# A change to a kernel

A Trainium2 kernel in raw Bass. Each change is traced through the code before it is run; then its result is given, and at the end why.

## The inputs

From the reference program:

~~~python
D_MODEL = 1024
BATCH = 1
SEQ = 512
DEPTH = 1
GRID_W = 64
CTX_LEN = 256
NA_HEADS = 8
NA_HEAD_DIM = 64
NA_WIDTH = NA_HEADS * NA_HEAD_DIM
NA_KH = 8
NA_KW = 16
NA_QB_W = 16
NA_KB_W = NA_QB_W + NA_KW
NA_NCB = GRID_W // NA_QB_W
HG_HEADS = 4
HG_DK = 128
HG_WIDTH = HG_HEADS * HG_DK
HG_CHUNK = 64
MIX_WIDTH = NA_WIDTH + HG_WIDTH
IN_COLS = 3 * NA_WIDTH + 5 * HG_WIDTH
PEER_HEADS = 8
PEER_NKEYS = 128
PEER_EXPERTS = PEER_NKEYS * PEER_NKEYS
PEER_TOPK = 16
PEER_DQ = 256
PEER_BLOCK = 128
N_MOD = 6
EPS = 1e-6
DEPTH_2 = 2
N_MEM = 256
HEAD_DIM = 64
N_MEM_HEADS = 4
MEM_WIDTH = N_MEM_HEADS * HEAD_DIM
CONV_WIDTH = D_MODEL - MEM_WIDTH
CONV_K = 3
N_Q_HEADS = CONV_WIDTH // HEAD_DIM
N_KV_HEADS = 4
GROUP = N_Q_HEADS // N_KV_HEADS
Q_WIDTH = N_Q_HEADS * HEAD_DIM
KV_WIDTH = N_KV_HEADS * HEAD_DIM
A_PROJ = 3 * CONV_WIDTH + MEM_WIDTH
B_PROJ = Q_WIDTH + MEM_WIDTH
WINDOW = 128
BLOCK = 128
REL_BUCKETS = 32
REL_MAX_DIST = 128
N_A = DEPTH_2 // 2
N_B = DEPTH_2 - N_A
def setup_inputs(seed=0):
    out = dict(first_inputs(seed))
    for name, value in second_inputs(seed + 1).items():
        if name != "x":
            out[name + "_2"] = value
    return out
def setup_inputs(seed=0):
    import zlib
    import numpy as np
    out = dict(_drawn_inputs(seed))
    spreads = {}
    factors = {'b_mod': 3.397,
     'norm1': 3.205,
     'na_rpb': 8.0,
     'hg_lb': 3.259,
     'hg_norm': 4.134,
     'kv_norm_2': 6.553,
     'b_sinks_2': 8.0,
     'mem_norm_2': 8.0}
    for name, (base, spread) in spreads.items():
        noise = np.random.default_rng([zlib.crc32(name.encode()), seed]).standard_normal(out[name].shape)
        drawn = base * np.exp(spread * noise) if base else spread * noise
        out[name] = jnp.asarray(drawn.astype(out[name].dtype))
    for name, factor in factors.items():
        out[name] = (out[name] * factor).astype(out[name].dtype)
    return out
~~~

## The kernel

This version passes the check below. Parts that the changes do not touch are left out, as marked.

~~~python
from contextlib import ExitStack
import math
import numpy as np
import concourse.bass as bass
from concourse import mybir
from concourse.alu_op_type import AluOpType as ALU
ACT = mybir.ActivationFunctionType
AX = mybir.AxisListType
F32 = mybir.dt.float32
F32R = mybir.dt.float32r
U32 = mybir.dt.uint32
ds = bass.ds
P = 128
D, T, L, MEM = 1024, 512, 256, 256
KC = D // P
TT, LT = T // P, L // P
# ... lines 17 to 26 left out
PE_H, NKEYS, TOPK = 8, 128, 16
# ... lines 28 to 39 left out
SMALL_AT = [(sum(SMALL_WIDTHS[:n]), w) for n, w in enumerate(SMALL_WIDTHS)]
SMALL = sum(SMALL_WIDTHS)
def bucket_starts():
    half = BUCKETS // 2
# ... lines 44 to 56 left out
        self.before, self.per, self.turn, self.done = self.done, per, i * per + self.done, 0
# ... lines 58 to 60 left out
def program(nc, io, out):
# ... lines 62 to 73 left out
    ps = whole.enter_context(nc.psum_tensor("ps", [P, 8, 512], F32))
    const = sb("const", [P, SMALL])
    ident, ones, vA, vB, sinks, pick, eps = [const[:, at:at + n] for at, n in SMALL_AT]
# ... lines 77 to 94 left out
        sp.nop(nofuse=True)
# ... lines 96 to 117 left out
        sp.nop(nofuse=True)
# ... lines 119 to 142 left out
    def product(pe, parts, u, t, bank, hi, lo, n=KC, chunk_in=None):
# ... lines 144 to 222 left out
    with front:
# ... lines 224 to 233 left out
        def three_pass(pe, bank, u, hi, lo, arrived=None):
# ... lines 235 to 244 left out
        with ExitStack() as local:
# ... lines 246 to 310 left out
            with nc.Block() as block:
# ... lines 312 to 349 left out
                def _(pe):
# ... lines 351 to 406 left out
                    def weigh(n):
                        r, b = n // BLOCKS, n % BLOCKS
                        if b == 0:
                            pe.wait_ge(staged, turn_of[r, VT2] + 1)
                            if r:
                                pe.wait_ge(pair_out, r)
                        pe.wait_ge(pT_ready, 2 * n + 2)
                        for t in range(KEYS // P):
                            tile = 2 * b + t if t < 2 else 2 * BLOCKS + t - 2
                            for h in range(2):
                                hp = slice(DH * h, DH * h + DH)
                                mm = pe.matmul(ps[hp, 6, b * P:(b + 1) * P], v[:, r % 2, tile, hp], pT[:, n % 2, h, t * P:(t + 1) * P],
                                               start=t == 0, stop=t == KEYS // P - 1)
                        mm.then_inc(weighed, 1)
# ... lines 421 to 567 left out
                def _(dve):
# ... lines 569 to 572 left out
                    def low(k):
                        src, hi, lo = chunk(k)
# ... lines 575 to 604 left out
                    for a in range(2):
                        last = dve.tensor_tensor(mod[:, 0:2 * KC, a], ps[:, 7, 0:4 * M_FIRST].rearrange("p (m a) -> p m a", a=2)[:, :, a],
# ... lines 607 to 609 left out
                    for a in range(2):
                        last = dve.scalar_tensor_tensor(gain1[:, :, a], mod[:, KC:2 * KC, a], 1.0, vA[:, ROWS_A["norm1"]:ROWS_A["norm1"] + KC], ALU.add, ALU.mult)
# ... lines 612 to 632 left out
        with ExitStack() as local:
# ... lines 634 to 678 left out
            GROUPS = (range(0, 4), range(4, LEVELS))
            def place(n):
                return n % 3, n // 3
            def halves(x, n, d):
                half = CH >> (n + 1)
                y = x.rearrange("p (b e j) -> p b e j", e=2, j=half)
                lo, hi = y[:, :, 0, :], y[:, :, 1, :]
# ... lines 686 to 689 left out
            with nc.Block() as block:
# ... lines 691 to 898 left out
                def _(dve):
# ... lines 900 to 922 left out
                    def cut_args(i, d, g):
                        for l in GROUPS[g]:
# ... lines 925 to 930 left out
                            last = dve.tensor_tensor(ok, wide, bk, ALU.subtract)
                        last.then_inc(args, 1)
                    def cut_parts(i, d, g):
                        dve.wait_ge(exps, 8 * i + 4 * d + 3 + g)
                        for l in GROUPS[g]:
                            half = CH >> (l + 1)
                            lo, hi = 0, half
# ... lines 938 to 940 left out
                            last = dve.tensor_tensor(x, x, both(q_key, l, q_at, k0 + k_at), ALU.mult)
# ... lines 942 to 1026 left out
    def residual_block(name, n, tiles, pieces, gate, prefetched=SPLIT, again=None):
        per, turns_ = SPLIT, n // SPLIT
        with ExitStack() as local:
            parts = split_buffers(local, name)
            sqr = sb(f"{name}_sqr", [P, 2, T], on=local)
            with nc.Block() as block:
# ... lines 1033 to 1066 left out
                def _(dve):
                    def add(u, i):
                        projected(dve, u, i)
                        x = xT[:, ds(i * per + u, 1), :].rearrange("p a t -> p (a t)")
                        if gate is None:
                            dve.tensor_tensor(x, ps[:, u, :], x, ALU.add).then_inc(evacuated[u], 1)
                        else:
                            dve.scalar_tensor_tensor(x, ps[:, u, :], gate(i * per + u), x, ALU.mult, ALU.add).then_inc(evacuated[u], 1)
# ... lines 1075 to 1088 left out
    class Memory:
# ... lines 1090 to 1093 left out
        def load(self, sp):
            sp.dma_start(xT[:, :, :], io["x"].rearrange("p (k t) -> p k t", t=T)).then_inc(self.x_in, 16)
            sp.dma_start(memT[:, :, :], io["mem"].rearrange("p (k t) -> p k t", t=MEM)).then_inc(self.mem_in, 16)
        def square(self, act):
            act.wait_ge(self.mem_in, 16)
            for g in range(4):
                act.activation(self.sq[:, g, :], memT[:, 2 * g:2 * g + 2, :].rearrange("p k n -> p (k n)"), ACT.Square).then_inc(self.squared, 1)
# ... lines 1101 to 1124 left out
    RING = 14
    HK = PE_H * TOPK
    GROUPS = 4
    PER = P // GROUPS
    ROUND = PER // 8
    ROUNDS, TOKENS = PER // ROUND, GROUPS * ROUND
    PITCH = PER - ROUND
    ring = sb("pe_ring", [P, RING, D], on=local)
    htok = sb("pe_htok", [P, TT, D], on=local)
    spot = sb("pe_spot", [P, 2, GROUPS, (ROUND + 1) * PER - ROUND], on=local)
    idx = sb("pe_idx", [P, TT, HK], U32, on=local)
    idxf = sb("pe_idxf", [P, 2, HK], on=local)
    vidx = sb("pe_vidx", [P, 2, P], U32, on=local)
    g = sb("pe_g", [P, TT, HK], on=local)
    dots = sb("pe_dots", [P, 2, HK], on=local)
    wgt = sb("pe_wgt", [P, 2, HK], on=local)
    PAIR = 2
    soft = sb("pe_soft", [P, PAIR, TOPK], on=local)
    total = sb("pe_total", [P, PAIR], on=local)
    iota16 = sb("pe_iota16", [P, TOPK], on=local)
    HT = T // 2
    work = sb("la_work", [P, 10 * HT], on=local)
# ... lines 1147 to 1153 stand in the diff
        return nc.alloc_sbuf_tensor_at(name, shape, dt, offset=where[holder] + 4 * at)
    qT = within("la_w_hi", "pe_qT", 0, [P, 2, T])
    keysT = within("la_w_hi", "pe_keysT", 2 * T, [P, 2, 2, NKEYS])
    cand = within("la_w_hi", "pe_cand", 3 * T, [P, PAIR, TOPK, TOPK])
    match = within("la_w_hi", "pe_match", 4 * T, [P, 2, PAIR * TOPK, TOPK])
    top, itopf, placef = [within("la_w_hi", f"pe_{x}", 6 * T + n * 64, [P, 2, PAIR, TOPK]) for n, x in enumerate(("top", "itopf", "placef"))]
    itop, place = [within("la_w_hi", f"pe_{x}", 6 * T + n * 64, [P, 2, PAIR, TOPK], U32) for n, x in ((3, "itop"), (4, "place"))]
    picked = within("la_w_hi", "pe_picked", 6 * T + 5 * 64, [P, 2, PAIR * TOPK])
# ... lines 1162 to 1183 left out
    land = [sem(f"pe_land{k}") for k in range(RING)]
    keys_in, q_ready, scored, s_ready, h_turned, h_left, mem_left, iota_in = (sem("pe_keys_in"), sem("pe_q_ready"), sem("pe_scored"), sem("pe_s_ready"),
                                                                      sem("pe_h_turned"), sem("pe_h_left"), sem("pe_mem_left"), sem("pe_iota_in"))
    soft_arg, soft_exp, idx_ready, pe_v, vidx_turned, vidx_ready = (sem("pe_soft_arg"), sem("pe_soft_exp"), sem("pe_idx_ready"), sem("pe_chain"),
                                                              sem("pe_vidx_turned"), sem("pe_vidx_ready"))
    dot_done, gelu_done, wgt_done, wgt_turned, spot_ready, v_used = (sem("pe_dot_done"), sem("pe_gelu_done"), sem("pe_wgt_done"), sem("pe_wgt_turned"),
                                                               sem("pe_spot_ready"), sem("pe_v_used"))
    y_out, y_turned, y_added, y_squared, y_summed = sem("pe_y_out"), sem("pe_y_turned"), sem("pe_y_added"), sem("pe_y_squared"), sem("pe_y_summed")
# ... lines 1192 to 1203 left out
    UNIT_U = 2 * TOPK
    GROUPS_U, GROUP_U, GROUP_V = 7, 8, 10
    EARLY, HEAD = GROUPS_U * GROUP_U, 12
    AHEAD, STEP, LAG = 14, 3, 5
    TURN_AT, SUM_AT, SQUARES_AT = (108, 84), (16, 32), 60
    def gathers():
        v_next = P - 4 * (UNIT_U // 2 + 12)
# ... lines 1211 to 1223 left out
        v_next = P - GROUPS_U * (GROUP_U + GROUP_V)
        for j in range(v_next):
            yield "v", 1, j
        for j in range(EARLY):
            yield "u", 2, j
            yield "v", 1, v_next
            v_next += 1
            if j % GROUP_U == GROUP_U - 1:
                for k in range(v_next, v_next + GROUP_V):
                    yield "v", 1, k
                v_next += GROUP_V
        for j in range(EARLY, P):
# ... lines 1236 to 1263 stand in the diff
        def __init__(self, *lines):
            self.tick, self.lines = 0, [[next(steps), steps] for steps in lines]
        def until(self, at):
            while self.lines:
# ... lines 1268 to 1282 left out
    for at, group in enumerate(FF_GROUPS):
# ... lines 1284 to 1295 left out
    UNIT_SHARE = 2.5
# ... lines 1297 to 1299 left out
        at = n % PRODUCTS
# ... lines 1301 to 1310 left out
    for at in range(PRODUCTS):
        BANK.append(4 + at % BANKS)
    for at in range(PRODUCTS):
# ... lines 1314 to 1339 left out
    def units_of(p, block_):
        mem = [(True, pr, tt) for pr in range(PAIRS) for tt in range(2)]
        return mem if block_ == 0 else mem + [(False, i, tt) for i in range(SWA_H // 2) for tt in range(2)]
# ... lines 1343 to 1351 left out
    with nc.Block() as block:
        @block.sync
        def _(sp):
            def load_keys(h):
                if h >= 2:
                    sp.wait_ge(scored, h - 1)
                sp.dma_start(keysT[:, h % 2, :, :], io["keys"][h * P:(h + 1) * P, :].rearrange("p (s k) -> p s k", s=2)).then_inc(keys_in, 16)
            load_keys(0)
            sp.dma_start(iota16[:, :], io["const_iota16"]).then_inc(iota_in, 16)
# ... lines 1361 to 1391 left out
            for p in range(2):
# ... lines 1393 to 1403 left out
                for j in range(KC):
                    tile(n, io["a_out"], j * P)
                    n += 1
# ... lines 1407 to 1414 stand in the diff
                    tile(n, io["b_q"] if kind == "q" else io["w_kv"], (i + 2 * (kind == "v")) * P)
                    n += 1
                if p == 0:
                    sp.wait_ge(st_used, AT_KV)
                    sp.nop(nofuse=True)
                    sp.dma_start(biases[0][:, :, :], io["swa_bias"].rearrange("p (h n) -> p h n", h=SWA_H)).then_inc(bias_in, 16)
# ... lines 1421 to 1427 left out
        @block.gpsimd
        def _(pool):
# ... lines 1430 to 1439 stand in the diff
                    if j % TOPK == 0:
# ... lines 1441 to 1449 stand in the diff
                    pool.nop(nofuse=True)
                    at = token(j)
                    pool.indirect_dma_start(ring[:, n % RING, :], None, io["v"], bass.IndirectOffsetOnAxis(vidx[:, t % 2, at:at + 1], 0)).then_inc(land[n % RING], 16)
        @block.tensor
        def _(pe):
            def route(h):
# ... lines 1456 to 1466 left out
                for side in range(2):
                    pe.wait_ge(q_ready, 2 * h + side + 1)
                    for t in range(TT):
                        mm = pe.matmul(ps[:, 6 + side, t * P:(t + 1) * P], qT[:, side, t * P:(t + 1) * P], keysT[:, h % 2, side, :], start=True, stop=True)
                mm.then_inc(scored, 1)
            def turn_indices(t):
# ... lines 1473 to 1479 stand in the diff
                if t:
                    pe.wait_ge(spot_ready, ROUNDS * t)
# ... lines 1482 to 1521 stand in the diff
                mm.then_inc(y_summed, 1)
# ... lines 1523 to 1538 stand in the diff
                    pe.wait_ge(st_free[BANK[n]], FREED[n])
            def part(n, i, k, hi, lo, first, last):
                pe.matmul(slot(n), parts_hi[:, n % SPLIT, i, :], hi[:, k, :], start=first, stop=False)
                pe.matmul(slot(n), parts_hi[:, n % SPLIT, i, :], lo[:, k, :], start=False, stop=False)
                return pe.matmul(slot(n), w_lo[:, n % RAW, i, :], hi[:, k, :], start=False, stop=last)
            def product(n, hi, lo, chunks=range(KC), arrived=None):
# ... lines 1545 to 1550 left out
            def opening(n, hi, lo, beside, arrived, order=None, chunks=range(KC), held=None):
# ... lines 1552 to 1561 left out
                for u in range(BANKS):
                    if u in begun:
                        part(n + u, order[-1], chunks[order[-1]], hi, lo, False, True).then_inc(st_used, 1)
# ... lines 1565 to 1571 left out
                pe.matmul(ps[:, 7, 0:HT], ones[:, :], sqr[:, k % SQR, :], start=k == 0, stop=k == KC - 1).then_inc(ss_added, 1)
            def all_free(n, banks):
# ... lines 1574 to 1580 stand in the diff
                    mem, i, tt = units[u]
                    if u >= 2:
# ... lines 1583 to 1625 left out
                for s in range(len(units) + 3):
                    if s < len(units):
# ... lines 1628 to 1643 stand in the diff
                for c in range(2):
                    evacuated_(pe, n + c)
                    for tt in range(2):
                        mm = pe.transpose(ps[:, 7, (2 * c + tt) * P:(2 * c + tt + 1) * P], v_raws[p][:, c, tt * P:(tt + 1) * P], ident[:, :])
# ... lines 1648 to 1680 left out
            def half(p, beside):
                n = p * PRODUCTS
                if p:
                    pe.wait_ge(y_added, 2 * TT)
# ... lines 1685 to 1687 left out
                steps = attention(p, 0, n)
# ... lines 1689 to 1703 left out
                steps, first = attention(p, 1, n), True
                for i, (kind, _) in enumerate(QKV[p]):
                    if i >= BANKS:
# ... lines 1707 to 1709 left out
                        else:
                            product(n + i, b_hi, b_lo, arrived=(lambda at: pe.wait_ge(b_lo_in, b_chunks(p, 2) + at + 1)) if first else None)
                            first = False
# ... lines 1713 to 1740 left out
            pe.wait_ge(h_left, TT)
            for n in range(len(mem_tiles)):
                u, bank = n % 4, ps[:, n // 2, n % 2 * MEM:(n % 2 + 1) * MEM]
# ... lines 1744 to 1756 left out
            for t in range(2):
                turn_weights(t)
                for j in range(P):
                    sum_v(t, j)
                    if t and j in SUM_AT:
                        turn_sum(0, SUM_AT.index(j))
                    if j == TURN_AT[t]:
# ... lines 1764 to 1769 stand in the diff
            beside = Beside(sums_beside(), turns_beside())
            half(0, beside)
# ... lines 1772 to 1774 left out
        def _(act):
            link = Chain(act, la_a)
            def route(h):
# ... lines 1778 to 1783 left out
                for side in range(2):
                    for t in range(TT):
                        last = act.activation(s_of[t][:, h, side, :], ps[:, 6 + side, t * P:(t + 1) * P], ACT.Copy)
                last.then_inc(s_ready, 1)
            def exps(t, u):
# ... lines 1789 to 1799 stand in the diff
                    act.wait_ge(v_used, t * P + (r - 1) * TOKENS)
                if r == ROUNDS - 1 and t < 2:
                    act.wait_ge(vidx_ready, t + 2)
                act.activation(spot[:, r % 2, :, PITCH:PITCH + (PER + 1) * (ROUND - 1) + 1:PER + 1],
                               ps[:, 3, HT + P:2 * HT].rearrange("p (g i) -> p g i", g=GROUPS)[:, :, r * ROUND:(r + 1) * ROUND], ACT.Copy).then_inc(spot_ready, 1)
            def leave(t):
                act.wait_ge(v_used, (t + 1) * P)
                if t:
                    act.wait_ge(y_summed, t)
# ... lines 1809 to 1833 stand in the diff
                    return
# ... lines 1835 to 1837 left out
                else:
                    routed(act, TT - 1, PE_H - 1)
                nk = chunks_of(n)
                act.activation(parts_hi[:, n % SPLIT, 0:nk, :], raw(n, nk), ACT.Copy).then_inc(st_hi, 1)
            def root(p, norm):
                cols = slice(p * HT, (p + 1) * HT)
                bank, e = (ps[:, 3, 0:HT], 0) if norm < 0 else (ps[:, 7, 0:HT], 1)
                if norm < 0:
                    act.wait_ge(y_summed, 2 * p + 2)
# ... lines 1847 to 1851 left out
                act.activation(rstd[:, cols], rstd[:, cols], ACT.Exp, scale=-0.5).then_inc(rooted, 1)
            def chunk_out(p, norm, k, gain_at):
# ... lines 1854 to 1856 left out
                    act.activation(h_hi[:, k, :], x, ACT.Copy, scale=vB[:, gain_at + k:gain_at + k + 1]).then_inc(h_hi_in, 1)
# ... lines 1858 to 1864 stand in the diff
                    mem, i, tt = units[u]
                    act.wait_ge(at_logits, base + u + 1)
                    lo = blocks_of(p, units[u])[0] * P
                    if mem and u >= 3:
                        act.wait_ge(at_turned, base + u - 2)
                    for b in range(2):
                        if not mem:
                            h = i // GROUP * 2 * GROUP + b * GROUP + i % GROUP
                            act.activation(es[:, u % 3, b:b + 1], sinks[:, h:h + 1], ACT.Exp, bias=nmx[:, u % 3, b:b + 1])
                        src = score_bank(p, u)[:, b * HT:(b + 1) * HT] if mem else s_att[:, u % 3, b, lo:HT]
                        last = act.activation(s_att[:, u % 3, b, lo:HT], src, ACT.Exp, bias=nmx[:, u % 3, b:b + 1], accum_out=den[:, u % 3, b:b + 1])
                    last.then_inc(at_exps, 1)
                def turned_out(u):
                    act.wait_ge(at_turned, base + u + 1)
                    if u >= 2:
                        act.wait_ge(at_weighed, base + u - 1)
                    first = blocks_of(p, units[u])[0]
                    act.activation(pT[:, u % 2, :].rearrange("p (b m n) -> p b (m n)", b=2, m=2)[:, :, first * P:],
                                   turn_bank(p, units, u).rearrange("p (b n) -> p b n", b=2)[:, :, first * P:], ACT.Copy).then_inc(at_pT, 1)
                def out_hi(u):
                    mem, i, tt = units[u]
                    act.wait_ge(at_weighed, base + u + 1)
                    act.activation(b_hi[:, i + CT if mem else i, :], out_bank, ACT.Copy).then_inc(b_hi_in, 1)
                for s in range(len(units) + 3):
                    if 2 <= s < len(units) + 2:
# ... lines 1890 to 1903 stand in the diff
                    if kind == "in":
# ... lines 1905 to 1933 left out
            def half(p, beside):
# ... lines 1935 to 1947 left out
                steps = attention(p, 0)
# ... lines 1949 to 1974 left out
                steps = attention(p, 1)
# ... lines 1976 to 1999 left out
            for t in range(TT):
                act.wait_ge(h_turned, t + 1)
                act.activation(htok[:, t, :], ps[:, 2 * (t % 2):2 * (t % 2) + 2, :].rearrange("p b n -> p (b n)"), ACT.Copy).then_inc(h_left, 1)
# ... lines 2003 to 2052 left out
        def _(dve):
# ... lines 2054 to 2093 left out
            def experts(t, u, heads):
                n = len(heads)
                cols = slice(heads[0] * TOPK, (heads[-1] + 1) * TOPK)
# ... lines 2097 to 2099 left out
                for side in range(2):
                    last = dve.tensor_tensor(match[:, side, 0:n * TOPK, :], placef[:, side, 0:n, :].rearrange("p t k -> p (t k)").unsqueeze(2).broadcast_to([P, n * TOPK, TOPK]),
                                             iota16[:, :].unsqueeze(1).broadcast_to([P, n * TOPK, TOPK]), ALU.is_equal)
                link(last)
                for side in range(2):
                    m4 = match[:, side, 0:n * TOPK, :].rearrange("p (t k) a -> p t k a", t=n)
                    last = dve.tensor_tensor(m4, m4, itopf[:, side, 0:n, :].unsqueeze(2).broadcast_to([P, n, TOPK, TOPK]), ALU.mult)
                link(last)
# ... lines 2108 to 2120 stand in the diff
                link(dve.tensor_tensor(g[:, t, cols].rearrange("p (t k) -> p t k", t=n), soft[:, 0:n, :], total[:, 0:n].unsqueeze(2).broadcast_to([P, n, TOPK]), ALU.mult))
            def choose(t, u):
# ... lines 2123 to 2125 left out
            def dot(t, j):
                n = TURN["u", t, j]
                dve.wait_ge(land[n % RING], 16 * (n // RING + 1))
                dve.tensor_tensor_reduce(ring[:, n % RING, :], ring[:, n % RING, :], htok[:, t, :], 1.0, 0.0, ALU.mult, ALU.add, dots[:, t % 2, j:j + 1]).then_inc(dot_done, 1)
            def token_indices(t):
                dve.wait_ge(vidx_turned, t + 1)
# ... lines 2132 to 2151 stand in the diff
                    kk = half * (KC // 2) + k
                    x = xT[:, kk, t * P:(t + 1) * P]
                    last = dve.scalar_tensor_tensor(x, ps[:, sum_bank(t, half), k * P:(k + 1) * P], mod[:, 5 * KC + kk, 0:1], x, ALU.mult, ALU.add)
                last.then_inc(y_added, 1)
            def dots_beside():
                for j in range(EARLY + HEAD, HK):
                    yield used_at("u", 2, j)
                    dot(2, j)
# ... lines 2160 to 2180 stand in the diff
                    return
                nk = chunks_of(n)
# ... lines 2183 to 2194 left out
                    dve.scalar_tensor_tensor(dst, slot(n), by, r, ALU.mult, ALU.mult).then_inc(freed(n), 1)
            def add_x(p, n, k):
# ... lines 2197 to 2203 stand in the diff
                    mem, i, tt = units[u]
                    dve.wait_ge(at_scored, base + u + 1)
                    if u >= 3:
                        dve.wait_ge(at_turned, base + u - 2)
                    lo = blocks_of(p, units[u])[0] * P
                    bank = score_bank(p, u).rearrange("p (b n) -> p b n", b=2)
                    if mem:
                        late(dve.tensor_reduce(mx[:, u % 3, :], bank, AX.X, ALU.max))
                    else:
                        if block_ and u == 2 * PAIRS:
                            dve.wait_ge(bias_in, 16 * (p + 1))
                        dve.nop(nofuse=True)
                        for b in range(2):
                            h = i // GROUP * 2 * GROUP + b * GROUP + i % GROUP
                            last = dve.tensor_tensor_reduce(s_att[:, u % 3, b, lo:HT], bank[:, b, lo:HT], bias[:, h, lo:HT], 1.0, sinks[:, h:h + 1],
                                                            ALU.add, ALU.max, mx[:, u % 3, b:b + 1])
                        late(last)
                    dve.tensor_scalar(nmx[:, u % 3, :], mx[:, u % 3, :], -1.0, None, ALU.mult).then_inc(at_logits, 1)
                def probs(u):
                    mem = units[u][0]
                    lo = blocks_of(p, units[u])[0] * P
                    dve.wait_ge(at_exps, base + u + 1)
                    if not mem:
                        late(dve.tensor_tensor(den[:, u % 3, :], den[:, u % 3, :], es[:, u % 3, :], ALU.add))
                    late(dve.reciprocal(rden[:, u % 3, :], den[:, u % 3, :]))
                    s = s_att[:, u % 3, :, lo:HT]
                    dve.tensor_tensor(s, s, rden[:, u % 3, :].unsqueeze(2).broadcast_to([P, 2, HT - lo]), ALU.mult).then_inc(at_probs, 1)
                def out_lo(u):
                    mem, i, tt = units[u]
                    c = i + CT if mem else i
                    dve.wait_ge(b_hi_in, out_chunk(p, block_, c) + 1)
                    dve.tensor_tensor(b_lo[:, c, :], out_bank, b_hi[:, c, :].bitcast(F32), ALU.subtract).then_inc(b_lo_in, 1)
                for s in range(len(units) + 3):
                    if s >= 4 and s % 2 == 0:
# ... lines 2238 to 2251 stand in the diff
                def hidden_lo(f):
                    dve.wait_ge(b_hi_in, b + f + 1)
# ... lines 2254 to 2294 left out
            def half(p, beside):
                n = p * PRODUCTS
# ... lines 2297 to 2305 stand in the diff
                    for u in range(SPLIT):
                        split_lo(u)
# ... lines 2308 to 2325 left out
                steps = attention(p, 0)
# ... lines 2327 to 2364 left out
                steps = attention(p, 1)
# ... lines 2366 to 2395 left out
            dve.wait_ge(h_left, TT)
# ... lines 2397 to 2430 left out
        half = CH >> (n + 1)
# ... lines 2432 to 2442 left out
def tiled(w, n=P):
    rows, cols = w.shape
    return w.reshape(rows // P, P, cols // n, n).transpose(2, 1, 0, 3).reshape(cols // n * P, rows // P * n)
def na_bias_table(rpb):
# ... lines 2447 to 2449 left out
    at = []
    for b in (0, 1, NA_NB - 1):
        q_col, k_col = b * NA_QB + col, NA_KC0[b] + j
        first = np.clip(q_col - NA_KW // 2, 0, GRID_W - NA_KW)
# ... lines 2454 to 2456 left out
    at = np.asarray(at).reshape(3, NA_H // 2, 2, P, NA_KH * 2 * NA_KW).transpose(1, 3, 2, 0, 4)
# ... lines 2458 to 2464 left out
    at = np.stack([np.where(inside, bucket * SWA_H + h, rel.size) for h in range(SWA_H)], 1)
# ... lines 2466 to 2494 left out
def kernel(**inputs):
# ... lines 2496 to 2498 left out
    arrays, io = {}, {}
    for name, a in layout(inputs).items():
        arrays[f"in_{name}"] = a
        io[name] = nc.dram_tensor(f"in_{name}", a.shape, mybir.dt.from_np(a.dtype), kind="ExternalInput").ap()
# ... lines 2503 to 2506 left out
~~~

## The check

Each version is built for the chip and then run in the instruction-level simulator with its race detector on. The run must end, and the outputs must be finite and agree with the reference within bounds. A version can fail by a data race, a semaphore race, a deadlock, NaN or inf, wrong values, a read of memory that it has not written, or a refusal by the build. The simulator fills memory that was never written with NaN and refuses most reads of bytes that still belong to an earlier tile. The race detector takes semaphore waits and drains, with what follows from them, as order. Queue order serves between TensorE's matmuls and transposes, except in the row-tile case below; on another engine it does not order a compute instruction's write after an earlier compute instruction's read, whatever the distance. It also counts as data races, when nothing orders them, two engines on one PSUM bank and 32-partition quadrant, reads included; two matmuls from different row tiles of one tiling mode into one bank and quadrant; and two Pool instructions in which different Q7 cores both read or both write the same 16 partitions, the cores being counted from each operand's start partition. A wait on an engine's compute instruction covers its earlier compute instructions. Most reads of SBUF or PSUM bytes last written under another tensor's name are refused, padding included.

## Change 1, to the kernel above

~~~diff
--- before.py
+++ after.py
@@ -1147,7 +1147,7 @@
     flat = lambda x: x.rearrange("p a n -> p (a n)")
     s_of = [x.rearrange("p (h s n) -> p h s n", h=PE_H, s=2) for x in
             (work[:, 0:2 * D], flat(yT[:, 0:4, :]), flat(yT[:, 4:8, :]), wring[:, 4 * D:6 * D])]
-    ytok, y_part = htok[:, 0, :], [htok[:, 2, :], htok[:, 3, :]]
+    ytok = htok[:, 0, :]
     RAW, BANKS = 5, 3
     parts_hi = sb("la_w_hi", [P, SPLIT, KC, P], F32R, on=local)
     def within(holder, name, at, shape, dt=F32):
@@ -1236,28 +1236,26 @@
             yield "u", 2, j
         for j in range(AHEAD):
             yield "u", 3, j
-        v_next = 0
-        for k in range(AHEAD, 2 * P):
-            while v_next < P and 8 * v_next <= 5 * (k - AHEAD):
-                yield "v", 2, v_next
-                v_next += 1
-            if k < P:
-                yield "u", 3, k
-            else:
-                yield "w", 3, k - P
+        for j in range(P):
+            yield "v", 2, j
+            if j + AHEAD < P:
+                yield "u", 3, j + AHEAD
+        for j in range(P):
+            yield "v", 3, j
     ORDER = list(gathers())
     TURN = {gather: n for n, gather in enumerate(ORDER)}
     assert len(TURN) == 2 * TT * P
     def used_at(kind, t, j):
         return TURN[kind, t, j] - TURN["u", 2, EARLY + HEAD] + LAG
     DOTTED = [used_at("u", t, HK - 1) for t in range(TT)]
-    HALF_DOTTED = used_at("u", 3, HK // 2 - 1)
-    SUMMED = [used_at("v", 2, P - 1), used_at("w", 3, P - 1)]
-    LAST = SUMMED[1] + 5 * STEP
+    def sum_at(t, j):
+        return used_at("v", t, j) + (2 * STEP if t == 3 else 0)
+    SUMMED = [sum_at(t, P - 1) for t in range(2, TT)]
+    LAST = SUMMED[1] + 6 * STEP
     def token(j):
         return PER * (j % GROUPS) + j // GROUPS
     def sum_bank(t, half):
-        return 0 if t >= 2 and half else 2
+        return 0 if t == 3 and half else 2
     def routed(eng, t, h):
         eng.wait_ge(idx_ready, COUNTED[t] + [h in u for u in UNITS[t]].index(True) + 1)
     class Beside:
@@ -1407,8 +1405,8 @@
                 ff_tiles(n, 0)
                 n += N_FF
                 if p:
-                    sp.wait_ge(v_used, (TT - 1) * P)
-                    sp.wait_ge(dot_done, (TT + 1) * HK)
+                    sp.wait_ge(v_used, TT * P)
+                    sp.wait_ge(dot_done, TT * HK)
                     sp.nop(nofuse=True)
                     sp.dma_start(biases[1], io["swa_bias"].rearrange("p (h n) -> p h n", h=SWA_H)).then_inc(bias_in, 16)
                 for kind, i in QKV[p]:
@@ -1430,10 +1428,7 @@
             def slot_free(n):
                 if n >= RING:
                     kind, t, j = ORDER[n - RING]
-                    if kind == "v":
-                        pool.wait_ge(v_used, t * P + j + 1)
-                    else:
-                        pool.wait_ge(dot_done, (t + (kind == "w")) * HK + j + 1)
+                    pool.wait_ge(dot_done if kind == "u" else v_used, t * P + j + 1)
             for n, (kind, t, j) in enumerate(gathers()):
                 slot_free(n)
                 if kind == "u":
@@ -1441,9 +1436,6 @@
                         routed(pool, t, j // TOPK)
                     pool.nop(nofuse=True)
                     pool.indirect_dma_start(ring[:, n % RING, :], None, io["u"], bass.IndirectOffsetOnAxis(idx[:, t, j:j + 1], 0)).then_inc(land[n % RING], 16)
-                elif kind == "w":
-                    pool.nop(nofuse=True)
-                    pool.indirect_dma_start(ring[:, n % RING, :], None, io["v"], bass.IndirectOffsetOnAxis(idx[:, t, j:j + 1], 0)).then_inc(land[n % RING], 16)
                 else:
                     if j == 0:
                         pool.wait_ge(vidx_ready, t + 1)
@@ -1473,7 +1465,7 @@
                 routed(pe, t, PE_H - 1)
                 if t:
                     pe.wait_ge(vidx_ready, t)
-                    pe.wait_ge(spot_ready, ROUNDS * t - 1)
+                    pe.wait_ge(spot_ready, ROUNDS * min(t, 2) - (t < 3))
                 pe.transpose(ps[:, 3, HT:HT + P], idxf[:, t % 2, :], ident[:, :]).then_inc(vidx_turned, 1)
             def turn_weights(t):
                 pe.wait_ge(wgt_done, t + 1)
@@ -1482,40 +1474,43 @@
                 if t == 2:
                     pe.wait_ge(rooted, 1)
                 pe.transpose(ps[:, 3, HT + P:2 * HT], wgt[:, t % 2, :], ident[:, :]).then_inc(wgt_turned, 1)
-            def sum_v(t, j):
+            def row_in(t, j):
                 if j == 0 and t:
                     pe.wait_ge(y_out, t)
                 if j % TOKENS == 0:
                     pe.wait_ge(spot_ready, ROUNDS * t + j // TOKENS + 1)
+                pe.wait_ge(land[TURN["v", t, j] % RING], 16 * (TURN["v", t, j] // RING + 1))
+            def sum_half(t, j, half):
                 n, at = TURN["v", t, j], token(j)
-                pe.wait_ge(land[n % RING], 16 * (n // RING + 1))
                 grp, i = at // PER, at % PER
                 lo = PER * (i % ROUND) + PITCH - ROUND * (i // ROUND)
-                for half in range(2):
-                    mm = pe.matmul(ps[PER * grp:PER * grp + PER, half, :], spot[:, j // TOKENS % 2, grp, lo:lo + PER],
-                                   ring[:, n % RING, half * 512:(half + 1) * 512], start=i == 0, stop=i == PER - 1)
-                mm.then_inc(v_used, 1)
+                return pe.matmul(ps[PER * grp:PER * grp + PER, half, :], spot[:, j // TOKENS % 2, grp, lo:lo + PER],
+                                 ring[:, n % RING, half * 512:(half + 1) * 512], start=i == 0, stop=i == PER - 1)
+            def sum_v(t, j):
+                row_in(t, j)
+                sum_half(t, j, 0)
+                sum_half(t, j, 1).then_inc(v_used, 1)
+            def sum_rows(t, first):
+                for j in range(first, first + GROUPS):
+                    row_in(t, j)
+                for j in range(first, first + GROUPS):
+                    sum_half(t, j, 0)
+                for j in range(first, first + GROUPS):
+                    sum_half(t, j, 1).then_inc(v_used, 1)
             def turn_sum(t, half):
                 bank = sum_bank(t, half)
-                if t < 3:
-                    pe.wait_ge(y_out, t + 1)
-                else:
-                    pe.wait_ge(dot_done, (TT + 1) * HK)
-                if t or half:
-                    pe.wait_ge(y_added, 2 * t + (half if t < 2 else 0))
+                pe.wait_ge(y_out, t + 1)
+                if bank == 2 and (t or half):
+                    pe.wait_ge(y_added, 2 * t + half)
                 for k in range(KC // 2):
                     at = (half * (KC // 2) + k) * P
-                    if t < 3:
-                        mm = pe.transpose(ps[:, bank, k * P:(k + 1) * P], ytok[:, at:at + P], ident[:, :])
-                    else:
-                        pe.matmul(ps[:, bank, k * P:(k + 1) * P], y_part[0][:, at:at + P], ident[:, :], start=True, stop=False)
-                        mm = pe.matmul(ps[:, bank, k * P:(k + 1) * P], y_part[1][:, at:at + P], ident[:, :], start=False, stop=True)
+                    mm = pe.transpose(ps[:, bank, k * P:(k + 1) * P], ytok[:, at:at + P], ident[:, :])
                 mm.then_inc(y_turned, 1)
             def add_squares(t):
                 pe.wait_ge(y_squared, t + 1)
                 if t == 1:
-                    pe.wait_ge(vidx_ready, TT - 1)
-                if t == 0:
+                    pe.wait_ge(vidx_ready, TT)
+                if t % 2 == 0:
                     pe.wait_ge(spot_ready, ROUNDS * (t + 1) + SQUARES_AT // TOKENS + 2)
                 for k in range(KC):
                     mm = pe.matmul(ps[:, 3, t % 2 * P:(t % 2 + 1) * P], ones[:, :], ytok[:, k * P:(k + 1) * P], start=k == 0, stop=k == KC - 1)
@@ -1523,16 +1518,23 @@
             def sums_beside():
                 yield DOTTED[2] + 3 * STEP
                 turn_weights(2)
-                for j in range(P):
-                    yield used_at("v", 2, j)
-                    sum_v(2, j)
+                for t in (2, 3):
+                    for j in range(0, P, GROUPS):
+                        yield sum_at(t, j + GROUPS - 1)
+                        sum_rows(t, j)
             def turns_beside():
-                for t in (2, 3):
-                    yield SUMMED[t - 2] + (2 if t == 2 else 1) * STEP
-                    for half in range(2):
-                        turn_sum(t, half)
-                    yield SUMMED[t - 2] + (5 if t == 2 else 4) * STEP
-                    add_squares(t)
+                yield DOTTED[3] + 3 * STEP
+                turn_weights(3)
+                for half in range(2):
+                    yield sum_at(3, SUM_AT[half])
+                    turn_sum(2, half)
+                yield sum_at(3, SQUARES_AT)
+                add_squares(2)
+                yield SUMMED[1] + 2 * STEP
+                for half in range(2):
+                    turn_sum(3, half)
+                yield SUMMED[1] + 5 * STEP
+                add_squares(3)
             def taken(n):
                 pe.wait_ge(st_lo, n + 1)
                 if FREED[n]:
@@ -1574,7 +1576,7 @@
                 for bank in banks:
                     if bank in BANK[:n]:
                         pe.wait_ge(st_free[bank], BANK[:n].count(bank))
-            def attention(p, block_, n):
+            def attention(p, block_, n, midway=lambda s: None):
                 units, base = units_of(p, block_), unit_base(p, block_)
                 s_att, pT, out_bank = s_atts[p], pTs[p], out_banks[p]
                 def score(u):
@@ -1628,16 +1630,19 @@
                         score(s)
                     if 2 <= s < len(units) + 2:
                         turn(s - 2)
+                    midway(s)
                     if s >= 3:
                         weigh_v(s - 3)
                     yield
                 pe.wait_ge(at_exps, base + len(units))
             def attend(p, block_, n, beside):
-                steps = attention(p, block_, n)
+                def tick(s):
+                    if 2 <= s < len(units_of(p, block_)) + 2:
+                        beside(UNIT_SHARE / 2)
+                steps = attention(p, block_, n, tick)
                 all_free(n, (4, 5, 6))
                 for s in range(len(units_of(p, block_)) + 3):
-                    if 2 <= s < len(units_of(p, block_)) + 2:
-                        beside(UNIT_SHARE)
+                    tick(s)
                     next(steps)
                 next(steps, None)
             def turn_values(p, n):
@@ -1764,6 +1769,7 @@
                         turn_indices(t + 1)
                     if t and j == SQUARES_AT:
                         add_squares(0)
+            turn_indices(3)
             turn_sum(1, 0)
             turn_sum(1, 1)
             add_squares(1)
@@ -1789,11 +1795,11 @@
                 act.wait_ge(soft_arg, COUNTED[t] + u + 1)
                 n = len(UNITS[t][u])
                 act.activation(soft[:, 0:n, :], soft[:, 0:n, :], ACT.Exp).then_inc(soft_exp, 1)
-            def gelu(t, part=slice(0, HK)):
-                act.wait_ge(dot_done, t * HK + part.stop)
+            def gelu(t):
+                act.wait_ge(dot_done, (t + 1) * HK)
                 if t >= 2:
                     act.wait_ge(wgt_turned, t - 1)
-                act.activation(wgt[:, t % 2, part], dots[:, t % 2, part], ACT.Gelu).then_inc(gelu_done, 1)
+                act.activation(wgt[:, t % 2, :], dots[:, t % 2, :], ACT.Gelu).then_inc(gelu_done, 1)
             def place_weights(t, r):
                 act.wait_ge(wgt_turned, t + 1)
                 if ROUNDS * t + r >= 2:
@@ -1809,25 +1815,29 @@
                 act.activation(ytok, ps[:, 0:2, :].rearrange("p b n -> p (b n)"), ACT.Copy).then_inc(y_out, 1)
             def square(t):
                 act.wait_ge(y_added, 2 * t + 2)
-                if t == 3:
-                    act.wait_ge(y_summed, t)
                 act.activation(ytok.rearrange("p (k n) -> p k n", k=KC), xT[:, :, t * P:(t + 1) * P], ACT.Square).then_inc(y_squared, 1)
             def gelus_beside():
                 yield DOTTED[2] + STEP
                 gelu(2)
-                yield HALF_DOTTED + STEP
-                gelu(3, slice(0, HK // 2))
                 yield DOTTED[3] + STEP
-                gelu(3, slice(HK // 2, HK))
+                gelu(3)
             def weights_beside():
                 for r in range(ROUNDS):
-                    yield used_at("v", 2, (r - 1) * TOKENS) + STEP if r >= 2 else DOTTED[2] + 4 * STEP
+                    yield sum_at(2, (r - 1) * TOKENS - 1) + STEP if r >= 2 else DOTTED[2] + 4 * STEP
                     place_weights(2, r)
+                yield DOTTED[3] + 4 * STEP
+                place_weights(3, 0)
                 yield SUMMED[0] + STEP
                 leave(2)
-                yield SUMMED[0] + 4 * STEP
-                square(2)
-                yield SUMMED[1] + 3 * STEP
+                for r in range(1, ROUNDS):
+                    if r >= 2:
+                        yield sum_at(3, (r - 1) * TOKENS - 1) + STEP
+                    place_weights(3, r)
+                    if r == 3:
+                        square(2)
+                yield SUMMED[1] + STEP
+                leave(3)
+                yield SUMMED[1] + 4 * STEP
                 square(3)
             def split_hi(n):
                 if n >= 2 * PRODUCTS:
@@ -1858,7 +1868,7 @@
                 if base + k >= SQR:
                     act.wait_ge(ss_added, base + k + 1 - SQR)
                 act.activation(sqr[:, k % SQR, :], x, ACT.Square).then_inc(sq_done, 1)
-            def attention(p, block_):
+            def attention(p, block_, midway=lambda s: None):
                 units, base = units_of(p, block_), unit_base(p, block_)
                 s_att, pT, out_bank = s_atts[p], pTs[p], out_banks[p]
                 def exps_of(u):
@@ -1890,14 +1900,17 @@
                         turned_out(s - 2)
                     if s >= 4 and s % 2 == 0:
                         out_hi(s - 3)
+                    midway(s)
                     if s < len(units):
                         exps_of(s)
                     yield
             def attend(p, block_, beside):
-                steps = attention(p, block_)
+                def tick(s):
+                    if s < len(units_of(p, block_)):
+                        beside(UNIT_SHARE / 2)
+                steps = attention(p, block_, tick)
                 for s in range(len(units_of(p, block_)) + 3):
-                    if s < len(units_of(p, block_)):
-                        beside(UNIT_SHARE)
+                    tick(s)
                     next(steps)
             def feed_forward(p, layer, n, beside):
                 for kind, which in FF_STEPS:
@@ -2108,13 +2121,10 @@
                 for side in range(2):
                     last = dve.tensor_reduce(picked[:, side, 0:n * TOPK], match[:, side, 0:n * TOPK, :], AX.X, ALU.add)
                 link(last)
-                experts_in = dve.scalar_tensor_tensor(idx[:, t, cols], picked[:, 0, 0:n * TOPK], float(NKEYS), picked[:, 1, 0:n * TOPK], ALU.mult, ALU.add)
-                if t == 2:
-                    dve.wait_ge(vidx_turned, 1)
-                if t == 3:
-                    experts_in.then_inc(idx_ready, 1)
-                else:
-                    dve.scalar_tensor_tensor(idxf[:, t % 2, cols], picked[:, 0, 0:n * TOPK], float(NKEYS), picked[:, 1, 0:n * TOPK], ALU.mult, ALU.add).then_inc(idx_ready, 1)
+                dve.scalar_tensor_tensor(idx[:, t, cols], picked[:, 0, 0:n * TOPK], float(NKEYS), picked[:, 1, 0:n * TOPK], ALU.mult, ALU.add)
+                if t >= 2:
+                    dve.wait_ge(vidx_turned, t - 1)
+                dve.scalar_tensor_tensor(idxf[:, t % 2, cols], picked[:, 0, 0:n * TOPK], float(NKEYS), picked[:, 1, 0:n * TOPK], ALU.mult, ALU.add).then_inc(idx_ready, 1)
                 dve.wait_ge(soft_exp, COUNTED[t] + u + 1)
                 link(dve.tensor_reduce(total[:, 0:n], soft[:, 0:n, :], AX.X, ALU.add))
                 link(dve.reciprocal(total[:, 0:n], total[:, 0:n]))
@@ -2132,20 +2142,9 @@
                 if t >= 2:
                     dve.wait_ge(v_used, (t - 1) * P)
                 dve.tensor_copy(vidx[:, t % 2, :], ps[:, 3, HT:HT + P]).then_inc(vidx_ready, 1)
-            def weigh(t, part=slice(0, HK)):
-                after = t + (part.start > 0) + 1
-                dve.wait_ge(gelu_done, after)
-                dve.tensor_tensor(wgt[:, t % 2, part], wgt[:, t % 2, part], g[:, t, part], ALU.mult).then_inc(wgt_done, 1)
-            def add_row(j):
-                n, y, w = TURN["w", 3, j], y_part[j % 2], wgt[:, 1, j:j + 1]
-                dve.wait_ge(land[n % RING], 16 * (n // RING + 1))
-                if j % (HK // 2) == 0:
-                    dve.wait_ge(wgt_done, TT + j // (HK // 2))
-                if j < 2:
-                    dve.tensor_scalar(y, ring[:, n % RING, :], w, None, ALU.mult).then_inc(dot_done, 1)
-                else:
-                    dve.wait_ge(dot_done, TT * HK + j - 1)
-                    dve.scalar_tensor_tensor(y, ring[:, n % RING, :], w, y, ALU.mult, ALU.add).then_inc(dot_done, 1)
+            def weigh(t):
+                dve.wait_ge(gelu_done, t + 1)
+                dve.tensor_tensor(wgt[:, t % 2, :], wgt[:, t % 2, :], g[:, t, :], ALU.mult).then_inc(wgt_done, 1)
             def add_sum(t, half):
                 dve.wait_ge(y_turned, 2 * t + half + 1)
                 for k in range(KC // 2):
@@ -2160,21 +2159,17 @@
                 for j in range(HK):
                     yield used_at("u", 3, j)
                     dot(3, j)
-                for j in range(HK):
-                    yield used_at("w", 3, j)
-                    add_row(j)
             def weights_beside():
-                yield DOTTED[2] + 2 * STEP
-                weigh(2)
-                yield HALF_DOTTED + 2 * STEP
-                weigh(3, slice(0, HK // 2))
-                yield DOTTED[3] + 2 * STEP
-                weigh(3, slice(HK // 2, HK))
+                for t in (2, 3):
+                    yield DOTTED[t] + 2 * STEP
+                    weigh(t)
             def sums_beside():
-                for t in (2, 3):
-                    yield SUMMED[t - 2] + (3 if t == 2 else 2) * STEP
-                    for half in range(2):
-                        add_sum(t, half)
+                for half in range(2):
+                    yield sum_at(3, SUM_AT[half]) + STEP
+                    add_sum(2, half)
+                yield SUMMED[1] + 3 * STEP
+                for half in range(2):
+                    add_sum(3, half)
             late = Chain(dve, la_v)
             def split_lo(n):
                 if n >= 2 * PRODUCTS:
@@ -2197,7 +2192,7 @@
                 dve.wait_ge(st_used, n + 1)
                 x = xT[:, k, p * HT:(p + 1) * HT]
                 dve.tensor_tensor(x, slot(n), x, ALU.add).then_inc(freed(n), 1)
-            def attention(p, block_):
+            def attention(p, block_, midway=lambda s: None):
                 units, base = units_of(p, block_), unit_base(p, block_)
                 s_att, out_bank, bias = s_atts[p], out_banks[p], biases[p]
                 def logits(u):
@@ -2238,14 +2233,17 @@
                         out_lo(s - 3)
                     if s < len(units):
                         logits(s)
+                    midway(s)
                     if 0 < s <= len(units):
                         probs(s - 1)
                     yield
             def attend(p, block_, beside):
-                steps = attention(p, block_)
+                def tick(s):
+                    if s < len(units_of(p, block_)):
+                        beside(UNIT_SHARE / 2)
+                steps = attention(p, block_, tick)
                 for s in range(len(units_of(p, block_)) + 3):
-                    if s < len(units_of(p, block_)):
-                        beside(UNIT_SHARE)
+                    tick(s)
                     next(steps)
             def feed_forward(p, layer, n, beside):
                 b = b_chunks(p, 1 + 2 * layer)
@@ -2297,9 +2295,10 @@
                 r = rstd[:, p * HT:(p + 1) * HT]
                 if p == 0:
                     dve.memset(gated[:, 0:2], 0.0)
-                    add_sum(1, 0)
                     for j in range(EARLY, EARLY + 3):
                         dot(2, j)
+                    token_indices(3)
+                    add_sum(1, 0)
                     add_sum(1, 1)
                     for j in range(EARLY + 3, EARLY + 8):
                         dot(2, j)
~~~

### Trace

**Step 1. Inventory, in diff order.**
- Aliases: `y_part` (htok 2, 3) goes; `ytok` stays htok 0.
- `gathers`: the "w" rows become "v",3; `sum_at`, `SUMMED`, `LAST` and `sum_bank` change (bank 0 only for t=3, half 1).
- SP: bias load waits `v_used` 512 and `dot_done` 512.
- Pool: `slot_free` and the "w" branch.
- PE: `turn_indices` waits, `sum_rows`, `turn_sum`, `add_squares`, beside lists, `midway` in attention, added `turn_indices(3)`. Banks 0 to 3.
- ACT: whole-tile `gelu`, `square`, `place_weights(3,*)`, `leave(3)`, `midway`.
- DVE: `idxf` for t=3, `weigh`, `add_row` removed, `sums_beside`, `midway`, `token_indices(3)` before `add_sum(1,0)`.

**Step 2. Gather order and ring.** Let b be the position of ("u",2,68). Then u2,127 is b+59, and u3,0..13 are b+60..73. v2,j is b+74+2j up to j=113, paired with u3,14+j at the next place. v2,114 is b+302, v2,127 is b+315, and v3,j is b+316+j. Tiles 2 and 3 each supply 128 u and 128 v, which matches the assertion's 2*TT*P. Does a group of four deadlock the 14-slot ring? v2 rows j..j+3 span 7 positions, so the last needs the slot 7 places before the group's first row. That slot belongs to an earlier group or an already dotted u. v3 groups span 4. Closed by RING=14.

**Step 3. Counts.** `slot_free` waits `t * P + j + 1`. `sum_rows` increments `v_used` once per row, in row order, on the half-1 matmul. TensorE matmuls complete in program order, so this also covers half 0. `dot_done` ends at 512, and the SP wait of 512/512 can be met.

**Step 4. Accumulation.** Rows 0..3 have i=0 and groups 0..3, hence four quadrants, each with start=True. Row 4 has i=1 and start=False; row 127 is i=31 and stops. Reordering half 0 of four rows before half 1 interleaves different quadrants and banks only. `first_mm` clears per bank and quadrant, so no partial sum is lost. Spot rounds change every 16 rows, a multiple of 4, and `row_in` waits at j%16==0.

**Step 5. Bank 3 in the prologue.** ROUNDS=8, TOKENS=16. `turn_indices(1)` waits spot 7, t=2 waits 15, t=3 waits 16. At 16, ACT has finished every bank-3 read of tiles 0 and 1. DVE reads the new transpose after `vidx_turned` 4, and `add_squares(1)` waits `vidx_ready` 4. `root` waits `y_summed` 2, which is later still. Does `token_indices(3)` overwrite vidx slot 1 too soon? `dve.wait_ge(v_used, (t - 1) * P)` is 256, so all tile-1 rows were gathered. PE reaches `turn_indices(3)` without needing `add_sum(1,0)`, so the DVE reordering makes no cycle.

**Step 6. idxf.** Tile 3 writes slot 1. The DVE wait is `vidx_turned` 2, which is `turn_indices(1)` at t=0, j=108. The placing of `experts(3,*)` on DVE is left out. The gather list puts most of tile 0's rows beside tile 1's u rows, so no cycle is shown.

**Step 7. Weights of tile 3.** Ticks: DOTTED[3] is 301+5=306. gelu is at 309, weigh at 312, turn_weights(3) at 315, place(3,0) at 318. gelu(3) waits `wgt_turned` 2, freeing slot 1. turn_weights(3) waits spot 24, so ACT's bank-3 reads of tile 2 are over. place(3,0) waits `v_used` 368 for its spot slot; place(3,1) waits 384. SUMMED[0] is 320, leave(2) is at 323, and the first sum_rows(3,0) at 330 waits `y_out` 3. Banks 0 and 1 are thus not rewritten while ACT reads them.

**Step 8. Sums of tile 2 beside tile 3.** sum_at(3,j)=327+j. turn_sum(2,0) at 343 writes bank 2 after `y_added` 4; turn_sum(2,1) at 359 after 5. DVE adds at 346 and 362. turn_sum(3,0) waits 6. turn_sum(3,1) uses bank 0 after `y_out` 4, with ACT's read complete. No two engines meet in a bank here.

**Step 9. add_squares(2) in bank 3.** It is at tick 387, between groups ending at rows 59 and 63. It waits spot 24+3+2=29, so rounds 0..4 have been read. Round 5 waits `v_used` 384+64, given only by later matmuls of the same queue. No ACT read collides. turn_weights(2) already waited `rooted` 1, which protects columns 0:P.

**Step 10. ytok.** square(2) waits `y_added` 6, so the tile-2 transposes have read ytok. leave(3) waits `y_summed` 3, so add_squares(2) has read it. square(3) waits `y_added` 8. The removed `y_summed` wait in square is carried by leave(3) before it on ACT, whose `y_out` 4 leads through turn_sum(3) to `y_added` 8.

**Step 11. Deadlock by place in the streams.** place(3,3) is at sum_at(3,31)+3=361 and square(2) follows at once, waiting for a DVE add placed at 362. Here a waiter stands one tick before its producer. If both fall in one beside call, or DVE needs nothing from ACT between the calls, it runs. Inside attention, an ACT block at the start of step s with the add in DVE's midway(s) would matter at even s: DVE's out_lo(s-3) waits for ACT's out_hi(s-3) behind the block. The call positions and product shares are in left-out lines, so this stays possible and unshown.

**Step 12. Midway.** PE's midway(k+1), its call for unit k-1, comes after turn(k-1). DVE's midway(k) comes before probs(k-1). A DVE add there, waiting for a PE turn three ticks earlier, could form a cycle. The half share is 1.25, about 2.5 ticks, so three ticks are one or two half calls. Only the adds at 346, 362 and near the end have this dependency. Attention block 1 of half 0 covers 16 units, about 81 ticks of 472; whether it contains 346 or 362 is not printed. ACT's place rounds wait for PE at three ticks' distance, but DVE is not blocked then and probs can proceed.

**Step 13. Operands and space.** No tensor grows. `idxf` and `vidx` shapes are unchanged, every PSUM access is by PE, ACT or DVE, and Pool reads vidx in SBUF.

**Step 14. Weighing.** No printed line gives a certain fault. The riskiest new memory access is add_squares(2) in bank 3 among live placements, closed by `pe.wait_ge(spot_ready, ROUNDS * (t + 1) + SQUARES_AT // TOKENS + 2)`. The remaining risk is a deadlock from the one-tick inversion of step 11 or the midway cycle of step 12, both dependent on unseen positions. The forecast is a pass, with deadlock as the main alternative.

Verdict before the run: it passes the check (chance of passing: 69 in 100).

### Result

The version deadlocked.

~~~text
DeadlockException: Deadlock detected!
simulate(): machine quiescent with 14 timeline(s) still parked — deadlock:
  Core 0: DVE waits for ACT, ACT waits for DVE.
  The program has branches, so an instruction said to be still to come may never run.
  Core 0: DVE is stuck at I-30382 (TensorTensor, kernel.py:2179): st_hi (Sem243) is 132 and must be >= 133. ACT I-25542 (Activation, kernel.py:1851) would add 1, but comes 3 instructions after I-25537, where ACT is stuck; 235 more instructions would add to it.
  Core 0: ACT is stuck at I-25537 (Activation, 
~~~

## Trying a fix

Step 11's one-tick inversion: DVE I-30382 needs `st_hi` 133 (now 132) before the add at 362; ACT I-25542 supplies it three instructions behind I-25537. The message cuts ACT's wait; likely `square(2)` awaits `y_added` 6. `square(2)` needs its own yield beyond 362.

~~~diff
--- before.py
+++ after.py
@@ -1835,4 +1835,5 @@
                     place_weights(3, r)
                     if r == 3:
+                        yield sum_at(3, SUM_AT[1]) + 2 * STEP
                         square(2)
                 yield SUMMED[1] + STEP
~~~

`square(2)` moves from 361 to 365, one `STEP` after the add at 362, so the split can pass first. The line stays ordered: `place_weights(3, 4)` is at 377, and `add_squares(2)` at 387 still follows both. No count or memory changes. The remaining risk is step 12's midway cycle at 463, if attention lies there, or a fault in the later half that this deadlock hid; both seem unlikely. Chance of passing: 83 in 100.

The patched version passed the check.

The run confirms that `square(2)` alone, one tick before its add, held up ACT; it does not show where attention falls against the ticks. The patched version was not run on a chip. The patch cures the fault: the waiter now stands at 365, after the producer at 362. It gives up no part of the change, since tile 2's square still runs beside tile 3's sums.

## Why change 1 failed

The deciding rule comes from the code and the message: a queue blocked at a wait cannot issue the later increment that its partner needs. The Trainium skill's "Debugging Trainium Hangs" counts unsatisfiable semaphore waits among the causes of hangs, so a chip would hang too (not run).

Before the change, `square(2)` had a yield of its own at `SUMMED[0] + 4 * STEP`, one `STEP` after its adds at `+ 3 * STEP`.

The trace in hindsight. Step 11 reached the right place and computed both ticks, then left the case with "this stays possible and unshown", and step 14 forecast a pass. Step 11's own conditions for a safe run, that both ticks fall in one call or that DVE needs nothing from ACT between the calls, were not established.

The printed code gave a reason for doubt. `split_hi` increments `st_hi`, a second hand-over from ACT, whereas step 11 named only `out_hi`; the DVE wait on `st_hi` stands in left-out lines and is known from the message. `square(3)` comes at `SUMMED[1] + 4 * STEP`, after adds at `+ 3 * STEP`. A square one tick ahead of its add breaks that pattern, and should have outweighed the many closed steps.

Step 12's worry about `midway(s)` before `probs(s - 1)` is not a second fault here: the patched version keeps those lines and ran to its end. The tick numbers of steps 7, 8 and 9 recount correctly. Step 2 has one slip: the last v2 row of a group stands 6 places after the first, so with 14 slots it needs the slot of the gather 8 places before the first row, not 7. In the paired stretch that is the first row of the preceding group, so its conclusion stands.

To carry over. When work is interleaved by tick into several engines' streams that also hand data to each other, list each wait's tick beside its producer's tick. Treat a waiter placed before its producer as a probable deadlock, even at a distance of one tick, unless the code shows that the producer's queue can reach its increment without anything that the blocked queue has still to issue.
